# A change to a kernel

A Trainium2 kernel in Tile. Each change is traced through the code before it is run; then its result is given, and at the end why.

## The inputs

From the reference program:

~~~python
D_MODEL = 1024
BATCH = 1
SEQ = 512
DEPTH = 1
N_RET_HEADS = 8
RET_HEAD_DIM = D_MODEL // N_RET_HEADS
RET_WIDTH = N_RET_HEADS * RET_HEAD_DIM
RET_CHUNK = 128
ROPE_BASE = 10000.0
CONV_WIDTH = D_MODEL
CONV_GROUPS = 8
CONV_K = 3
FFN_HIDDEN = -(-8 * D_MODEL // (3 * 256)) * 256
EPS = 1e-6
N_MOD = 6
IN_SPLITS = [RET_WIDTH, RET_WIDTH, RET_WIDTH, RET_WIDTH,
             CONV_WIDTH, CONV_WIDTH, CONV_WIDTH,
             D_MODEL, D_MODEL]
IN_COLS = sum(IN_SPLITS)
kernel_name = "hybrid_retention_shortconv_block"
_drawn_inputs = setup_inputs
def setup_inputs(seed: int = 0) -> dict:
    key = jax.random.key(seed)
    ks = jax.random.split(key, 20)
    D = D_MODEL
    nrm = lambda k, shape, fan_in, s=1.0: s * jax.random.normal(k, shape, jnp.float32) * fan_in ** -0.5
    x = jax.random.normal(ks[0], (BATCH, SEQ, D), jnp.float32)
    c = jax.random.normal(ks[1], (BATCH, D), jnp.float32)
    positions = jnp.broadcast_to(jnp.arange(SEQ, dtype=jnp.int32)[None, :], (BATCH, SEQ))
    return {
        "x": x,
        "c": c,
        "positions": positions,
        "ada_w": nrm(ks[2], (DEPTH, D, N_MOD * D), D, 0.1),
        "ada_b": 0.02 * jax.random.normal(ks[3], (DEPTH, N_MOD * D), jnp.float32),
        "norm_mix_g": 1.0 + 0.02 * jax.random.normal(ks[4], (DEPTH, D), jnp.float32),
        "w_in": nrm(ks[5], (DEPTH, D, IN_COLS), D),
        "conv_w": nrm(ks[6], (DEPTH, CONV_K, CONV_WIDTH), CONV_K),
        "ret_w_out": nrm(ks[7], (DEPTH, RET_WIDTH, D), RET_WIDTH),
        "conv_w_out": nrm(ks[8], (DEPTH, CONV_WIDTH, D), CONV_WIDTH),
        "mix_w_out": nrm(ks[9], (DEPTH, D, D), D),
        "norm_ffn_g": 1.0 + 0.02 * jax.random.normal(ks[10], (DEPTH, D), jnp.float32),
        "ffn_w_gate": nrm(ks[11], (DEPTH, D, FFN_HIDDEN), D),
        "ffn_w_up": nrm(ks[12], (DEPTH, D, FFN_HIDDEN), D),
        "ffn_w_down": nrm(ks[13], (DEPTH, FFN_HIDDEN, D), FFN_HIDDEN),
        "final_norm_g": 1.0 + 0.02 * jax.random.normal(ks[14], (D,), jnp.float32),
    }
def setup_inputs(seed=0):
    import zlib
    import numpy as np
    out = dict(_drawn_inputs(seed))
    spreads = {}
    factors = {'ada_b': 3.287,
     'norm_mix_g': 8.0,
     'ret_w_out': 2.746,
     'norm_ffn_g': 64.0,
     'final_norm_g': 8.292}
    for name, (base, spread) in spreads.items():
        noise = np.random.default_rng([zlib.crc32(name.encode()), seed]).standard_normal(out[name].shape)
        drawn = base * np.exp(spread * noise) if base else spread * noise
        out[name] = __import__('jax').numpy.asarray(drawn.astype(out[name].dtype))
    for name, factor in factors.items():
        out[name] = (out[name] * factor).astype(out[name].dtype)
    return out
~~~

## The kernel

This version passes the check below.

~~~python
import math
from contextlib import ExitStack
import numpy as np
import concourse.bass as bass
import concourse.tile as tile
from concourse import mybir
from concourse.masks import make_identity
from concourse._compat import with_exitstack
F32 = mybir.dt.float32
F32R = mybir.dt.float32r
BF16 = mybir.dt.bfloat16
I32 = mybir.dt.int32
AF = mybir.ActivationFunctionType
ALU = mybir.AluOpType
AX = mybir.AxisListType
P = 128
S = 512
D = 1024
H = 8
KT = D // P
NT = S // P
FFN = 2816
NF = FFN // P
EPS = 1e-6
TWOPI = 2.0 * math.pi
MAGIC = 1.5 * 2.0**23
HALF = 0.4999999
COL = {n: i * D for i, n in enumerate(("q", "k", "v", "g", "b", "c", "u", "ga", "gb"))}
ADA = {n: i * D for i, n in enumerate(("sh_m", "sc_m", "gt_m", "sh_f", "sc_f", "gt_f"))}
def inv_two_pi_parts():
    from fractions import Fraction
    rest = Fraction("0.15915494309189533576888376337251436203445964574045644874766734405889679763")
    parts = []
    for _ in range(5):
        m, e = math.frexp(float(rest))
        p = math.ldexp(round(m * 4096), e - 12)
        parts.append(p)
        rest -= Fraction(p)
    return parts
class InTurn:
    def __init__(self, tc, engine):
        self.tc, self.engine, self.strict, self.last = tc, engine, False, None
    def __getattr__(self, name):
        op = getattr(self.engine, name)
        def run(*args, **kw):
            if self.strict and self.last is not None:
                with self.tc.issue_after(self.last.ins):
                    self.last = op(*args, **kw)
            else:
                self.last = op(*args, **kw)
            return self.last
        return run
@with_exitstack
def block_kernel(ctx, tc, x, c, positions, ada_w, ada_b, norm_mix_g, w_in, conv_w, ret_w_out,
                 conv_w_out, mix_w_out, norm_ffn_g, ffn_w_gate, ffn_w_up, ffn_w_down,
                 final_norm_g, inv_freq, decay, out):
    nc = tc.nc
    pe, vec, act, pool = (InTurn(tc, e) for e in (nc.tensor, nc.vector, nc.scalar, nc.gpsimd))
    mm, transpose = pe.matmul, pe.transpose
    cp = ctx.enter_context(tc.tile_pool(name="cp", bufs=1))
    hp = ctx.enter_context(tc.tile_pool(name="hp", bufs=1))
    wp = ctx.enter_context(tc.tile_pool(name="wp", bufs=4))
    tp = ctx.enter_context(tc.tile_pool(name="tp", bufs=32))
    sp = ctx.enter_context(tc.tile_pool(name="sp", bufs=4))
    ps = ctx.enter_context(tc.tile_pool(name="ps", bufs=4, space=bass.MemoryType.PSUM))
    def slot(name, dt=F32, shape=None):
        return tp.tile(shape or [P, S], dt, tag="slot", name=name)
    def scr(name, dt=F32, shape=None):
        return tp.tile(shape or [P, S], dt, tag="scr", bufs=12, name=name)
    def misc(name, dt=F32):
        return tp.tile([P, S], dt, tag="misc", bufs=6, name=name)
    def acc(name):
        return ps.tile([P, S], F32, tag="acc", bufs=4, name=name)
    def aux(name, shape=None):
        return ps.tile(shape or [P, S], F32, tag="aux", bufs=2, name=name)
    def pv(name):
        return ps.tile([P, S], F32, tag="pv", bufs=2, name=name)
    def load_raw(src, k0, nk, n0, nn, name):
        t = wp.tile([P, nk, nn], F32, tag="raw", bufs=3, name=name)
        with tc.issue_after(load_raw.last.ins):
            load_raw.last = nc.sync.dma_start(
                t, src[k0 * P:(k0 + nk) * P, n0:n0 + nn].rearrange("(k p) n -> p k n", p=P))
        return t
    def split(view, shape, name, eng=None):
        hi = wp.tile(shape, F32R, tag="hi", name=name + "_h")
        act.copy(hi, view)
        lo = wp.tile(shape, F32R, tag="lo", name=name + "_l")
        (eng or vec).tensor_tensor(lo, view, hi.bitcast(F32), ALU.subtract)
        return hi, lo
    def split_act(src, name, hi=None, lo=None, eng=None):
        hi = slot(name + "_h", F32R) if hi is None else hi
        lo = slot(name + "_l", F32R) if lo is None else lo
        act.copy(hi, src)
        (eng or vec).tensor_tensor(lo, src, hi.bitcast(F32), ALU.subtract)
        return hi, lo
    def mm3(o, wh, wl, xh, xl, first, last):
        mm(o, lhsT=wl, rhs=xh, start=first, stop=False)
        mm(o, lhsT=wh, rhs=xl, start=False, stop=False)
        mm(o, lhsT=wh, rhs=xh, start=False, stop=last)
    HS = S // 2
    c_sb = cp.tile([P, KT], F32, name="c_sb")
    nc.sync.dma_start(c_sb, c.rearrange("o (p k) -> (o p) k", p=P))
    rows = cp.tile([P, P], F32, name="rows")
    vec.memset(rows, 0.0)
    R_ADA, R_GM, R_GF, R_CW = 0, 48, 56, 64
    small = nc.gpsimd
    pool.strict = True
    eps_t = cp.tile([P, 1], F32, name="eps_t")
    pool.memset(eps_t, EPS)
    ident = cp.tile([P, P], F32, name="ident")
    make_identity(nc, ident)
    ones32 = cp.tile([P, P], F32, name="ones32")
    pool.memset(ones32, 1.0)
    pool.strict = False
    blk = cp.tile([P, P], F32, name="blk")
    posi = cp.tile([P, HS], I32, name="posi")
    ivf = cp.tile([P, 1], F32, name="ivf")
    with tc.issue_after(pool.last.ins):
        small.dma_start(rows[0:48], ada_b.rearrange("o (r p) -> (o r) p", p=P))
        small.dma_start(rows[48:56], norm_mix_g.rearrange("o (r p) -> (o r) p", p=P))
        small.dma_start(rows[56:64], norm_ffn_g.rearrange("o (r p) -> (o r) p", p=P))
        small.dma_start(rows[64:88], conv_w.rearrange("o t (r p) -> (o t r) p", p=P))
        for i in range(2):
            small.dma_start(posi[64 * i:64 * i + 64],
                            positions[0, HS * i:HS * (i + 1)].partition_broadcast(64))
        small.dma_start(ivf, inv_freq.rearrange("(f o) -> f o", o=1))
        pool.memset(blk, 0.0)
        pool.memset(blk[0:64, 0:64], 1.0)
        pool.memset(blk[64:128, 64:128], 1.0)
    x2 = x[0].rearrange("(t p) (h n) -> t h p n", p=P, n=S)
    cs = cp.tile([P, KT], F32, name="cs")
    act.activation(cs, c_sb, AF.Silu)
    warm = cp.tile([P, 1], F32, name="warm")
    with tc.issue_after(act.last.ins):
        act.activation(warm, eps_t, AF.Sqrt)
    blkr = cp.tile([P, P], F32R, name="blkr")
    onesr = cp.tile([P, P], F32R, name="onesr")
    vecs = []
    def rows_by_feature():
        tr = aux("tr_rows")
        transpose(tr[:, 0:P], rows, ident)
        vecs.append(cp.tile([P, P], F32, name="vecs"))
        act.copy(vecs[0], tr[:, 0:P])
    aw = ada_w[0].rearrange("(p k) n -> p k n", p=P)
    aw6 = ada_w[0].rearrange("(p k) (s n) -> p k s n", p=P, n=D)
    def ada_sum(pieces, n, name, a=None, k0=0):
        first = a is None
        if first:
            a = sp.tile([P, n], F32, tag="adaacc", bufs=2, name=f"acc_{name}")
        for k, piece in enumerate(pieces, k0):
            m = n // len(piece)
            for i, w in enumerate(piece):
                o = a[:, i * m:(i + 1) * m]
                if first and k == k0:
                    vec.tensor_scalar_mul(o, w, cs[:, k:k + 1])
                else:
                    vec.scalar_tensor_tensor(o, w, cs[:, k:k + 1], o, ALU.mult, ALU.add)
        return a
    mod = {}
    for f in ("m", "f"):
        mod["a_" + f] = cp.tile([P, KT], F32, name="a_" + f)
        mod["s_" + f] = cp.tile([P, KT], F32, name="s_" + f)
    ada_raw = {}
    def ada_load(f, j, n):
        s0 = 0 if f == "m" else 3
        cols = slice(j * P, (j + n) * P)
        pieces = []
        if n == 1:
            raw = wp.tile([P, KT, 2, P], F32, tag="raw", bufs=3, name=f"ada_{f}{j}")
            for k in range(0, KT, 4):
                for i in range(2):
                    load_raw.last = nc.sync.dma_start(raw[:, k:k + 4, i],
                                                      aw6[:, k:k + 4, s0 + i, cols])
            pieces = [[raw[:, k].rearrange("p s n -> p (s n)")] for k in range(KT)]
        else:
            for k in range(0, KT, 4):
                raw = wp.tile([P, 4, 2, n * P], F32, tag="raw", bufs=3, name=f"ada_{f}{j}_{k}")
                for q, i in ((q, i) for q in range(0, 4, 2) for i in range(2)):
                    load_raw.last = nc.sync.dma_start(raw[:, q:q + 2, i],
                                                      aw6[:, k + q:k + q + 2, s0 + i, cols])
                pieces += [[raw[:, q].rearrange("p s n -> p (s n)")] for q in range(4)]
        ada_raw[f, j] = pieces
    def mod_first(pt, pieces, k0):
        for k in range(k0, k0 + 4):
            for i in range(2):
                mm(pt[:, i:i + 1], lhsT=pieces[k][0][:, i * P:(i + 1) * P], rhs=cs[:, k:k + 1],
                   start=k == 0 and i == 0, stop=k == KT - 1 and i == 1)
    def mod_vecs(f, j, n, a=None, pt=None):
        if pt is None:
            pt = aux(f"mod_{f}{j}")
            a = ada_sum(ada_raw.pop((f, j)), 2 * n * P, f"{f}{j}") if a is None else a
            for i in range(2 * n):
                mm(pt[:, i:i + 1], lhsT=a[:, i * P:(i + 1) * P], rhs=ones32[:, 0:1],
                   start=True, stop=True)
        r0 = R_ADA + ADA["sc_" + f] // P + j
        r1 = R_ADA + ADA["sh_" + f] // P + j
        g0 = (R_GM if f == "m" else R_GF) + j
        av = mod["a_" + f][:, j:j + n]
        vec.tensor_tensor(av, pt[:, n:2 * n], vecs[0][:, r0:r0 + n], ALU.add)
        vec.scalar_tensor_tensor(av, av, 1.0, vecs[0][:, g0:g0 + n], ALU.add, ALU.mult)
        vec.tensor_tensor(mod["s_" + f][:, j:j + n], pt[:, 0:n], vecs[0][:, r1:r1 + n], ALU.add)
    def half_ss(part, s, h, name):
        junk = sp.tile([P, S], BF16, tag="junk", bufs=2, name=f"{name}_j{h}")
        act.activation(junk[:, 0:part.shape[-1]], part, AF.Square, accum_out=s[:, h:h + 1])
    def row_rstd(s, name):
        r = sp.tile([P, 1], F32, tag="rr", name=name + "_r")
        vec.tensor_tensor(r, s[:, 0:1], s[:, 1:2], ALU.add)
        act.activation(r, r, AF.Sqrt, scale=1.0 / D, bias=eps_t)
        vec.reciprocal(r, r)
        return r
    ang, angh, ah = misc("ang"), misc("angh", F32R), misc("ah")
    fr, fy, ft = misc("fr"), misc("fy"), misc("ft")
    ivp = inv_two_pi_parts()
    def to_frac(o, a, scale, n):
        yield vec.tensor_scalar(fy[:, 0:n], a, scale, MAGIC, ALU.mult, ALU.add)
        yield vec.tensor_scalar(fy[:, 0:n], fy[:, 0:n], 1.0, -MAGIC, ALU.mult, ALU.add)
        if scale != 1.0:
            yield vec.tensor_scalar(o, a, scale, 0.0, ALU.mult, ALU.add)
            a = o
        yield vec.tensor_tensor(o, a, fy[:, 0:n], ALU.subtract)
    def add_scaled(o, a, scale):
        return vec.scalar_tensor_tensor(o, a, scale, o, ALU.mult, ALU.add)
    def rotary_steps():
        yield vec.tensor_copy(ang[:, 0:HS], posi)
        yield vec.tensor_scalar(ang[:, 0:HS], ang[:, 0:HS], ivf, None, ALU.mult)
        yield vec.tensor_copy(angh[:, 0:HS], ang[:, 0:HS])
        yield vec.tensor_copy(ah[:, 0:HS], angh[:, 0:HS].bitcast(F32))
        yield vec.tensor_tensor(ah[:, HS:S], ang[:, 0:HS], ah[:, 0:HS], ALU.subtract)
        f = fr[:, 0:HS]
        yield from to_frac(fr, ah, ivp[0], S)
        yield from to_frac(fr, fr, 1.0, S)
        yield from to_frac(ft, ah, ivp[1], S)
        yield vec.tensor_tensor(fr, fr, ft, ALU.add)
        yield from to_frac(ft[:, 0:HS], ah[:, 0:HS], ivp[2], HS)
        yield vec.tensor_tensor(f, f, ft[:, 0:HS], ALU.add)
        yield vec.tensor_tensor(f, f, fr[:, HS:S], ALU.add)
        yield add_scaled(f, ah[:, HS:S], ivp[2])
        yield add_scaled(f, ah[:, 0:HS], ivp[3])
        yield add_scaled(f, ah[:, HS:S], ivp[3])
        yield add_scaled(f, ah[:, 0:HS], ivp[4])
        yield from to_frac(f, f, 1.0, HS)
        yield vec.tensor_scalar(fr[:, HS:S], f, 1.0, 0.25, ALU.mult, ALU.add)
        yield from to_frac(fr[:, HS:S], fr[:, HS:S], 1.0, HS)
        yield vec.tensor_scalar(fr, fr, HALF, -HALF, ALU.min, ALU.max)
    rot = rotary_steps()
    def rotary(n):
        for _, _ in zip(range(n), rot):
            pass
    wi = w_in[0]
    xs = [[None] * 2 for _ in range(NT)]
    w_raw = {}
    def x_load():
        for t in range(NT):
            xt = wp.tile([P, 2, S], F32, tag="hi", name=f"x_{t}")
            xs[t] = [xt[:, h] for h in range(2)] + [xt.rearrange("p h n -> p (h n)")]
            load_raw.last = nc.sync.dma_start(xs[t][2], x[0, t * P:(t + 1) * P, :])
    def w_load(k):
        for n in "cub":
            w_raw[n, k] = scr(f"w_{n}0_{k}", F32, [P, 2, 2 * P])
            load_raw.last = nc.sync.dma_start(
                w_raw[n, k], wi[k * P:(k + 2) * P, COL[n]:COL[n] + 2 * P].rearrange(
                    "(k p) n -> p k n", p=P))
    pe.strict = pool.strict = act.strict = vec.strict = True
    def busy(n):
        pt = aux("busy")
        for _ in range(n):
            mm(pt[:, 0:P], lhsT=ident, rhs=ident, start=True, stop=True)
    Hh = hp.tile([P, KT, S], F32R, tag="Hh", name="Hh")
    Hl = hp.tile([P, KT, S], F32R, tag="Hl", name="Hl")
    xT = [wp.tile([P, 2, S], F32, tag="lo", name=f"xT_{k}") for k in range(0, KT, 2)]
    ssq = sp.tile([P, NT], F32, tag="ssq", bufs=1, name="ssq")
    r4 = sp.tile([P, NT], F32, tag="r4", bufs=1, name="r4")
    txs = {}
    def x_squares(t):
        junk = scr(f"n1_{t}", BF16, [P, D])
        if t == 1:
            vec.scalar_tensor_tensor(junk, xs[t][2], 1.0, xs[t][2], ALU.mult, ALU.mult,
                                     accum_out=ssq[:, t:t + 1])
        else:
            act.activation(junk, xs[t][2], AF.Square, accum_out=ssq[:, t:t + 1])
        act.activation(r4[:, t:t + 1], ssq[:, t:t + 1], AF.Sqrt, scale=1.0 / D, bias=eps_t)
    def x_scaled(t):
        r = r4[:, t:t + 1]
        vec.reciprocal(r, r)
        vec.tensor_scalar_mul(xs[t][2], xs[t][2], r)
        for h in range(2):
            txs[t, h] = (pv if t == 2 else acc)(f"tx_{t}{h}").rearrange("p (k n) -> p k n", n=P)
            for k in range(4):
                transpose(txs[t, h][:, k], xs[t][h][:, k * P:(k + 1) * P], ident)
    def x_by_feature(t):
        for h in range(2):
            for q in range(2):
                o = xT[2 * h + q][:, :, t * P:(t + 1) * P]
                i = txs[t, h][:, 2 * q:2 * q + 2]
                if h:
                    vec.tensor_copy(o, i)
                else:
                    act.copy(o, i)
    x_load()
    ada_load("m", 0, 1)
    w_load(0)
    ada_load("m", 1, 1)
    ada_load("m", 2, 2)
    w_load(2)
    busy(16)
    x_squares(0)
    x_squares(1)
    x_scaled(0)
    x_scaled(1)
    x_squares(2)
    x_by_feature(0)
    x_scaled(2)
    x_squares(3)
    rows_by_feature()
    x_by_feature(1)
    mod0 = aux("mod_m0")
    pieces = ada_raw.pop(("m", 0))
    mod_first(mod0, pieces, 0)
    x_scaled(3)
    x_by_feature(2)
    x_by_feature(3)
    mod_first(mod0, pieces, 4)
    mod_vecs("m", 0, 1, pt=mod0)
    busy(8)
    grp = [(n, i) for n in "cub" for i in range(2)]
    gps = {}
    for i, g in enumerate(grp):
        gps[g] = acc(f"p_{g[0]}0{g[1]}") if i < 4 else pv(f"p_{g[0]}0{g[1]}")
    wt, raws = {}, {}
    hist = []
    hlast = []
    def w_hi(n, k):
        raws[n, k] = w_raw.pop((n, k))
        wt[n, k] = [slot(f"w_{n}0_{k}_{z}", F32R, [P, 2, 2 * P]) for z in "hl"]
        act.copy(wt[n, k][0], raws[n, k])
    def w_lo(n, k):
        hi, lo = wt[n, k]
        vec.tensor_tensor(lo, raws.pop((n, k)), hi.bitcast(F32), ALU.subtract)
    h32 = {}
    def h_hi(k):
        h32[k] = xT[k // 2][:, k % 2]
        av, sv = mod["a_m"][:, k:k + 1], mod["s_m"][:, k:k + 1]
        act.activation(h32[k], h32[k], AF.Identity, scale=av, bias=sv)
        hist.append(act.copy(Hh[:, k, :], h32[k]))
    def h_lo(k):
        hlast.append(vec.tensor_tensor(Hl[:, k, :], h32.pop(k), Hh[:, k, :].bitcast(F32),
                                       ALU.subtract))
    sums = {}
    def some_sums(j, n, k0, k1):
        if j < KT:
            part = ada_raw["m", j][k0:k1]
            sums[j] = ada_sum(part, 2 * n * P, f"m{j}", sums.get(j), k0)
    def products(k):
        ops = []
        for part in range(3):
            at = k == 0 and part == 0, k == KT - 1 and part == 2
            x = (Hl if part == 2 else Hh)[:, k, :]
            for n, i in grp:
                w = wt[n, k - k % 2][1 if part == 0 else 0][:, k % 2, :]
                ops.append((gps[n, i], w[:, i * P:(i + 1) * P], x, at, (n, i)))
        if k == KT - 1:
            ops.sort(key=lambda o: grp.index(o[4]))
        for o, w, x, (first, last), _ in ops:
            yield mm(o, lhsT=w, rhs=x, start=first, stop=last)
    def run(steps, n):
        for _, _ in zip(range(n), steps):
            pass
    w_hi("c", 0)
    w_hi("u", 0)
    w_lo("c", 0)
    h_hi(0)
    w_lo("u", 0)
    w_hi("b", 0)
    w_lo("b", 0)
    h_lo(0)
    act.copy(blkr, blk)
    act.copy(onesr, ones32)
    steps = products(0)
    run(steps, 12)
    some_sums(1, 1, 0, KT)
    mod_vecs("m", 1, 1, sums[1])
    h_hi(1)
    run(steps, 6)
    some_sums(2, 2, 0, 2)
    h_lo(1)
    for j in range(2, KT, 2):
        if j + 2 < KT:
            ada_load("m", j + 2, 2)
            w_load(j + 2)
        steps = products(j - 1)
        run(steps, 8)
        some_sums(j, 2, 4 if j > 2 else 2, KT)
        for n in "cub":
            w_hi(n, j)
        w_lo("c", j)
        w_lo("u", j)
        mod_vecs("m", j, 2, sums[j])
        w_lo("b", j)
        h_hi(j)
        run(steps, 10)
        some_sums(j + 2, 2, 0, 2)
        h_lo(j)
        run(products(j), 18)
        h_hi(j + 1)
        some_sums(j + 2, 2, 2, 4)
        h_lo(j + 1)
    run(products(KT - 1), 18)
    pe.strict = pool.strict = act.strict = vec.strict = False
    gate_w = {}
    def gate_split(p, i):
        if i == 0:
            gate_w[p] = load_raw(wi, 0, KT, COL["g"] + 2 * p * P, 2 * P, f"w_g{p}").rearrange(
                "p k (h e c) -> p k h e c", h=2, e=2)
        hi, lo = split(gate_w[p][:, :, :, i, :], [P, KT, 2, 64], f"w_g{p}{i}")
        gate_w[p, i] = [w.rearrange("p k h c -> p k (h c)") for w in (hi, lo)]
    first_v = []
    with tc.issue_after(hist[-1].ins), tc.issue_after(hlast[-1].ins):
        raw = load_raw(wi, 0, KT, COL["v"], 2 * P, "w_v0")
        for h in range(2):
            first_v.append(split(raw[:, 4 * h:4 * h + 4, :], [P, 4, 2 * P], f"w_v0{h}"))
    hist.append(act.last)
    with tc.issue_after(vec.last.ins):
        rotary(1)
    vec.strict = True
    rotary(99)
    vec.strict = False
    later = []
    def after(n, fn):
        later.append([n, fn])
    def tick():
        due = [e for e in later if e[0] <= 1]
        later[:] = [[n - 1, fn] for n, fn in later if n > 1]
        for _, fn in due:
            fn()
    conv_in = [None] * KT
    def conv_taps(p, i, pt, u, cv):
        vec.tensor_tensor(u, pt, u, ALU.mult)
        f = 2 * p + i
        cw = [vecs[0][:, R_CW + 8 * t + f:R_CW + 8 * t + f + 1] for t in range(3)]
        vec.tensor_scalar_mul(cv, u, cw[2])
        vec.scalar_tensor_tensor(cv[:, 1:S], u[:, 0:S - 1], cw[1], cv[:, 1:S], ALU.mult, ALU.add)
        vec.scalar_tensor_tensor(cv[:, 2:S], u[:, 0:S - 2], cw[0], cv[:, 2:S], ALU.mult, ALU.add)
    cv0 = []
    cc = [scr(f"c0{i}") for i in range(2)]
    for i in range(2):
        act.copy(cc[i], gps["c", i])
    for i in range(2):
        cv0.append(misc(f"cv{i}"))
        conv_taps(0, i, gps["u", i], cc[i], cv0[i])
    for i in range(2):
        vec.tensor_tensor(cv0[i], gps["b", i], cv0[i], ALU.mult)
    ropeC = cp.tile([P, S], F32, name="ropeC")
    ropeS = cp.tile([P, S], F32, name="ropeS")
    def rope_tables():
        for half in range(2):
            a0 = slice(half * 64, half * 64 + 64)
            for dup in range(2):
                o0 = slice(dup * 64, dup * 64 + 64)
                t0 = slice(half * HS, half * HS + HS)
                with tc.issue_after(hist[-1].ins):
                    act.activation(ropeC[o0, t0], fr[a0, HS:S], AF.Sin, scale=TWOPI)
                    act.activation(ropeS[o0, t0], fr[a0, 0:HS], AF.Sin,
                                   scale=TWOPI if dup == 0 else -TWOPI)
    def rope(pt, name):
        a = scr(name + "_a")
        b = scr(name + "_b")
        vec.tensor_tensor(a, pt, ropeC, ALU.mult)
        vec.tensor_tensor(b[0:64], pt[64:128], ropeS[64:128], ALU.mult)
        vec.tensor_tensor(b[64:128], pt[0:64], ropeS[0:64], ALU.mult)
        vec.tensor_tensor(a, a, b, ALU.add)
        return split_act(a, name)
    def value(pt, name, into, b):
        pt = pt.rearrange("p (q n) -> p q n", n=P)
        mean = sp.tile([P, NT], F32, tag="vm", name=name + "_m")
        vec.tensor_reduce(mean, pt, axis=AX.X, op=ALU.add)
        vec.tensor_scalar_mul(mean, mean, 1.0 / P)
        vc = scr(name + "_c", F32, [P, NT, P])
        vec.tensor_tensor(vc, pt, mean.unsqueeze(2).to_broadcast([P, NT, P]), ALU.subtract)
        into[b] = split_act(vc, name, slot(name + "_h", F32R, [P, NT, P]),
                            slot(name + "_l", F32R, [P, NT, P]))
    def value_proj(p, eng=None):
        ws = first_v
        if p:
            raw = load_raw(wi, 0, KT, COL["v"] + 2 * p * P, 2 * P, f"w_v{p}")
            ws = [split(raw[:, 4 * s:4 * s + 4, :], [P, 4, 2 * P], f"w_v{p}{s}", eng)
                  for s in range(2)]
        for b in range(2):
            pt = acc(f"p_v{p}{b}")
            for k in range(KT):
                wh, wl = (w[:, k % 4, :] for w in ws[k // 4])
                for t in range(2):
                    ts = slice((2 * b + t) * P, (2 * b + t + 1) * P)
                    o = pt[:, 2 * t * P:2 * (t + 1) * P]
                    mm(o, lhsT=Hl[:, k, ts], rhs=wh, start=k == 0 and t == 0, stop=False)
                    mm(o, lhsT=Hh[:, k, ts], rhs=wl, start=False, stop=False)
                    mm(o, lhsT=Hh[:, k, ts], rhs=wh, start=False, stop=k == KT - 1 and t == 1)
            yield b, pt
            tick()
    def fm_gemm(pt, wh, wl, Ah, Al, ts=slice(0, S)):
        for k in range(KT):
            xh, xl = (Ah[:, k, ts], Al[:, k, ts]) if Al is not None else Ah[k]
            kh, kl = (wh[k], wl[k]) if isinstance(wh, list) else (wh[:, k, :], wl[:, k, :])
            mm3(pt[:, ts], kh, kl, xh, xl, k == 0, k == KT - 1)
        return pt
    def proj(src, col, Ah, Al, name, eng=None):
        raw = load_raw(src, 0, KT, col, 2 * P, "w_" + name)
        for i in range(2):
            wh, wl = split(raw[:, :, i * P:(i + 1) * P], [P, KT, P], f"w_{name}{i}", eng)
            yield i, fm_gemm(acc(f"p_{name}{i}"), wh, wl, Ah, Al)
            tick()
    def gate_proj(p):
        for i in range(2):
            gate_split(p, i)
            wh, wl = gate_w.pop((p, i))
            yield i, fm_gemm(acc(f"p_g{p}{i}"), wh, wl, Hh, Hl)
            tick()
    ret_in = [None] * H
    def retention(p, kk, qq, vv, gg):
        dec, ys, sm = {}, {}, {}
        yh = [scr(f"y{p}_{e}") for e in range(2)]
        sqs = {}
        def scores(u):
            i, j = divmod(u, NT)
            n = S - j * P
            if j == 0:
                dec[i] = misc(f"dec{2 * p + i}")
                with tc.issue_after(load_raw.last.ins):
                    nc.sync.dma_start(dec[i], decay[2 * p + i])
            st = aux(f"st{p}_{u}")
            mm3(st[:, 0:n], kk[i][0][:, j * P:(j + 1) * P], kk[i][1][:, j * P:(j + 1) * P],
                qq[i][0][:, j * P:], qq[i][1][:, j * P:], True, True)
            s32 = scr(f"sm{p}_{u}")
            vec.tensor_tensor(s32[:, 0:n], st[:, 0:n], dec[i][:, 0:n], ALU.mult)
            sh, sl = scr(f"sh{p}_{u}", F32R), scr(f"sl{p}_{u}", F32R)
            sm[u] = split_act(s32[:, 0:n], "", sh[:, 0:n], sl[:, 0:n])
        def values(u):
            i, j = divmod(u, NT)
            if j == 0:
                ys[i] = pv(f"y{p}{i}")
            vh, vl = (v[:, 2 * (j % 2) + i, :] for v in vv[j // 2])
            mm3(ys[i][:, j * P:], vh, vl, sm[u][0], sm[u][1], j == 0, j == NT - 1)
            if j == NT - 1:
                for e in range(2):
                    act.copy(yh[e][64 * i:64 * i + 64], ys[i][64 * e:64 * e + 64])
        def squares():
            sq = [scr(f"sq{p}{e}") for e in range(2)]
            for e in range(2):
                act.activation(sq[e], yh[e], AF.Square)
            vec.tensor_tensor(sq[0], sq[0], sq[1], ALU.add)
            sqs[0] = split_act(sq[0], "", scr(f"sq{p}_h", F32R), scr(f"sq{p}_l", F32R))
        rstd = [None]
        def variance():
            var = aux(f"var{p}")
            mm(var, lhsT=blkr, rhs=sqs[0][1], start=True, stop=False)
            mm(var, lhsT=blkr, rhs=sqs[0][0], start=False, stop=True)
            rstd[0] = scr(f"rstd{p}")
            act.activation(rstd[0], var, AF.Sqrt, scale=1.0 / P, bias=eps_t)
            vec.reciprocal(rstd[0], rstd[0])
            for e in range(2):
                yn = scr(f"yn{p}{e}")
                vec.tensor_tensor(yn, yh[e], gg[e], ALU.mult)
                vec.tensor_tensor(yn, yn, rstd[0], ALU.mult)
                ret_in[2 * p + e] = split_act(yn, f"ri{2 * p + e}")
        def step(u):
            if u < 8:
                scores(u)
            if u >= 1:
                values(u - 1)
        for u in range(9):
            after(2 + u, lambda u=u: step(u))
        after(11, squares)
        after(12, variance)
    for p in range(H // 2):
        kk, qq, vv, gg = {}, {}, {}, {}
        for i, pt in value_proj(p, pool if p == 1 else None):
            value(pt, f"v{p}{i}", vv, i)
        if p == 0:
            rope_tables()
        for i, pt in proj(wi, COL["k"] + 2 * p * P, Hh, Hl, f"k{p}"):
            kk[i] = rope(pt, f"k{p}{i}")
        for i, pt in proj(wi, COL["q"] + 2 * p * P, Hh, Hl, f"q{p}"):
            qq[i] = rope(pt, f"q{p}{i}")
        retention(p, kk, qq, vv, gg)
        for i, pt in gate_proj(p):
            gg[i] = slot(f"g{p}{i}")
            act.activation(gg[i], pt, AF.Silu)
    for i in range(2):
        conv_in[i] = split_act(cv0[i], f"ci{i}")
    for p in range(1, KT // 2):
        cc, uu = {}, {}
        for i, pt in proj(wi, COL["c"] + 2 * p * P, Hh, Hl, f"c{p}"):
            cc[i] = scr(f"c{p}{i}")
            act.copy(cc[i], pt)
        for i, pt in proj(wi, COL["u"] + 2 * p * P, Hh, Hl, f"u{p}"):
            uu[i] = scr(f"cv{2 * p + i}")
            conv_taps(p, i, pt, cc[i], uu[i])
        for i, pt in proj(wi, COL["b"] + 2 * p * P, Hh, Hl, f"b{p}"):
            vec.tensor_tensor(uu[i], pt, uu[i], ALU.mult)
            conv_in[2 * p + i] = split_act(uu[i], f"ci{2 * p + i}")
    def ret_out(p):
        raw = wp.tile([P, KT, 2 * P], F32, tag="raw", bufs=3, name=f"w_ya{p}")
        src = ret_w_out[0, :, 2 * p * P:2 * (p + 1) * P].rearrange(
            "(q h e c) n -> h e c q n", h=2, e=2, c=64)
        dst = raw.rearrange("p (q e) n -> p e q n", e=2)
        for h in range(2):
            for e in range(2):
                load_raw.last = nc.sync.dma_start(dst[64 * h:64 * h + 64, e], src[h, e])
        for i in range(2):
            wh, wl = split(raw[:, :, i * P:(i + 1) * P], [P, KT, P], f"w_ya{p}{i}")
            yield i, fm_gemm(acc(f"p_ya{p}{i}"), wh, wl, ret_in, None)
            tick()
    m_a = [None] * KT
    merged = [None] * KT
    for p in range(KT // 2):
        sg = {}
        for i, pt in proj(wi, COL["ga"] + 2 * p * P, Hh, Hl, f"ga{p}"):
            sg[i] = scr(f"sga{p}{i}")
            act.activation(sg[i], pt, AF.Sigmoid)
        for i, pt in ret_out(p):
            vec.tensor_tensor(sg[i], pt, sg[i], ALU.mult)
            m_a[2 * p + i] = sg[i]
        ada_load("f", 2 * p, 2)
        mod_vecs("f", 2 * p, 2)
    gate = {}
    def gate_vec(name):
        gate[name] = [misc(f"{name}_{h}") for h in range(2)]
        for h in range(2):
            with tc.issue_after(load_raw.last.ins):
                nc.sync.dma_start(
                    gate[name][h],
                    ada_b[0, ADA[name] + h * S:ADA[name] + (h + 1) * S].partition_broadcast(P))
        parts = {}
        def summed(j):
            raw = wp.tile([P, KT, 2 * P], F32, tag="raw", bufs=3, name=f"ada_{name}{j}")
            col = ADA[name] + 2 * j * P
            load_raw.last = nc.sync.dma_start(raw, aw[:, :, col:col + 2 * P])
            a = ada_sum([[raw[:, k]] for k in range(KT)], 2 * P, f"{name}{j}")
            gh = sp.tile([P, 2 * P], F32R, tag="gh", bufs=1, name=f"gh_{name}{j}")
            gl = sp.tile([P, 2 * P], F32R, tag="gl", bufs=1, name=f"gl_{name}{j}")
            parts[j] = split_act(a, "", gh, gl)
        def spread(j):
            gh, gl = parts.pop(j)
            pt = aux(f"gp_{name}{j}")
            mm(pt[:, 0:2 * P], lhsT=onesr, rhs=gl, start=True, stop=False)
            mm(pt[:, 0:2 * P], lhsT=onesr, rhs=gh, start=False, stop=True)
            gv = gate[name][j // 2][:, (j % 2) * 2 * P:(j % 2 + 1) * 2 * P]
            vec.tensor_tensor(gv, gv, pt[:, 0:2 * P], ALU.add)
        for j in range(4):
            after(2 * j + 1, lambda j=j: summed(j))
            after(2 * j + 2, lambda j=j: spread(j))
    for p in range(KT // 2):
        sg = {}
        for i, pt in proj(wi, COL["gb"] + 2 * p * P, Hh, Hl, f"gb{p}"):
            sg[i] = scr(f"sgb{p}{i}")
            act.activation(sg[i], pt, AF.Sigmoid)
        for i, pt in proj(conv_w_out[0], 2 * p * P, conv_in, None, f"yb{p}"):
            f = 2 * p + i
            vec.tensor_tensor(sg[i], pt, sg[i], ALU.mult)
            vec.tensor_tensor(sg[i], sg[i], m_a[f], ALU.add)
            merged[f] = split_act(sg[i], f"mg{f}")
        if p == 0:
            gate_vec("gt_m")
    def tm_gemm(src, acts, k0, nk, h, groups, early, name, cut=False):
        ws = []
        for kc in range(0, nk, 4):
            m = min(4, nk - kc)
            raw = load_raw(src, k0 + kc, m, h * S, S, f"w_{name}{h}_{kc}")
            for s in range(0, m, 2):
                ws.append(split(raw[:, s:s + 2, :], [P, 2, S], f"w_{name}{h}_{kc + s}"))
        parts = [(t, slice(0, S)) for t in range(NT)]
        if cut:
            parts[-1:] = [(NT - 1, slice(i * HS, (i + 1) * HS)) for i in range(2)]
        def one(k, i):
            t, cs = parts[i]
            wh, wl = ws[k // 2][0][:, k % 2, cs], ws[k // 2][1][:, k % 2, cs]
            ah, al = acts[k]
            ts = slice(t * P, (t + 1) * P)
            o = groups[i][:, cs]
            mm(o, lhsT=al[:, ts], rhs=wh, start=k == 0, stop=False)
            mm(o, lhsT=ah[:, ts], rhs=wl, start=False, stop=False)
            mm(o, lhsT=ah[:, ts], rhs=wh, start=False, stop=k == nk - 1)
        for k in range(early):
            for i in range(len(parts)):
                one(k, i)
        for i, part in enumerate(parts):
            for k in range(early, nk):
                one(k, i)
            yield part if cut else part[0]
    x1 = [[slot(f"x1_{t}_{h}") for h in range(2)] for t in range(NT)]
    with tc.issue_after(load_raw.last.ins):
        for t in range(NT):
            for h in range(2):
                nc.sync.dma_start(x1[t][h], x2[t, h])
    def add_gated(t, h, pt, g, cs=slice(0, S)):
        d = scr(f"dx_{g}{t}{h}_{cs.start}")[:, cs]
        vec.tensor_tensor(d, pt[:, cs], gate[g][h][:, cs], ALU.mult)
        vec.tensor_tensor(x1[t][h][:, cs], x1[t][h][:, cs], d, ALU.add)
    Gh = hp.tile([P, KT, S], F32R, tag="Hh", name="Gh")
    Gl = hp.tile([P, KT, S], F32R, tag="Hl", name="Gl")
    ss2 = [sp.tile([P, 2], F32, tag="ss", name=f"n2s_{t}") for t in range(NT)]
    def norm2(t):
        r = row_rstd(ss2[t], f"n2_{t}")
        xn = []
        for h in range(2):
            xn.append(scr(f"xn2_{t}{h}"))
            vec.tensor_scalar_mul(xn[h], x1[t][h], r)
        def rest():
            ts = slice(t * P, (t + 1) * P)
            for h in range(2):
                tx = aux(f"tx2_{t}{h}", [P, 4, P])
                for k in range(4):
                    nc.tensor.transpose(tx[:, k, :], xn[h][:, k * P:(k + 1) * P], ident)
                ks = slice(4 * h, 4 * h + 4)
                h32 = scr(f"h232_{t}{h}", F32, [P, 4, P])
                for k in range(4):
                    q = slice(4 * h + k, 4 * h + k + 1)
                    if k % 2:
                        act.activation(h32[:, k, :], tx[:, k, :], AF.Identity,
                                       scale=mod["a_f"][:, q], bias=mod["s_f"][:, q])
                    else:
                        vec.tensor_scalar(h32[:, k, :], tx[:, k, :], mod["a_f"][:, q],
                                          mod["s_f"][:, q], ALU.mult, ALU.add)
                act.copy(Gh[:, ks, ts], h32)
                vec.tensor_tensor(Gl[:, ks, ts], h32, Gh[:, ks, ts].bitcast(F32), ALU.subtract)
        after(1, rest)
    early_w = []
    raw = load_raw(ffn_w_gate[0], 0, KT, 0, 2 * P, "w_fg0")
    for i in range(2):
        wh, wl = [], []
        for k in range(0, KT, 4):
            h, l = split_act(raw[:, k:k + 4, i * P:(i + 1) * P], "",
                             slot(f"w_fg0{i}_{k}h", F32R, [P, 4, P]),
                             slot(f"w_fg0{i}_{k}l", F32R, [P, 4, P]))
            wh += [h[:, q, :] for q in range(4)]
            wl += [l[:, q, :] for q in range(4)]
        early_w.append((wh, wl))
    for h in range(2):
        groups = [acc(f"mix{h}_{t}") for t in range(NT)]
        for t in tm_gemm(mix_w_out[0], merged, 0, KT, h, groups, 4 if h == 0 else 0, "mix"):
            tick()
            add_gated(t, h, groups[t], "gt_m")
            half_ss(x1[t][h], ss2[t], h, f"n2_{t}")
            if h == 1:
                norm2(t)
    def first_ffn():
        ws, pts = list(early_w), [acc(f"p_fg0{i}") for i in range(2)]
        raw = load_raw(ffn_w_up[0], 0, KT, 0, 2 * P, "w_fu0")
        for i in range(2):
            ws.append(split(raw[:, :, i * P:(i + 1) * P], [P, KT, P], f"w_fu0{i}", pool))
            pts.append(acc(f"p_fu0{i}"))
        for half in range(2):
            for i in range(4):
                fm_gemm(pts[i], ws[i][0], ws[i][1], Gh, Gl, slice(half * HS, half * HS + HS))
                if half == 0 and i == 0:
                    tick()
                if half == 1 and i >= 2:
                    yield i - 2, pts[i - 2], pts[i]
    def swiglu(col):
        if col == 0:
            for i, pg, pu in first_ffn():
                g = scr(f"fg{col}_{i}")
                act.activation(g, pg, AF.Silu)
                vec.tensor_tensor(g, pu, g, ALU.mult)
                yield split_act(g, f"fa{i}")
            return
        gg = {}
        for i, pt in proj(ffn_w_gate[0], col, Gh, Gl, f"fg{col}"):
            gg[i] = scr(f"fg{col}_{i}")
            act.activation(gg[i], pt, AF.Silu)
        for i, pt in proj(ffn_w_up[0], col, Gh, Gl, f"fu{col}"):
            vec.tensor_tensor(gg[i], pt, gg[i], ALU.mult)
            yield split_act(gg[i], f"fa{col}_{i}")
    o2 = out[0].rearrange("(t p) (h n) -> t h p n", p=P, n=S)
    ss3 = [sp.tile([P, 3], F32, tag="ss3", name=f"nfs_{t}") for t in range(NT)]
    PARTS = ((0, 12), (12, 10))
    for part, (f0, nf) in enumerate(PARTS):
        af = []
        for q in range(nf // 2):
            af += swiglu((f0 + 2 * q) * P)
            if part == 0 and q == 2:
                gate_vec("gt_f")
        for h in range(2):
            groups = [acc(f"dn{part}{h}_{t}") for t in range(NT)]
            if part == 1 and h == 0:
                fg = [misc(f"fg_{i}") for i in range(2)]
                for i in range(2):
                    with tc.issue_after(load_raw.last.ins):
                        nc.sync.dma_start(
                            fg[i], final_norm_g[i * S:(i + 1) * S].partition_broadcast(P))
            if part == 0 or h == 0:
                for t in tm_gemm(ffn_w_down[0], af, f0, nf, h, groups, nf - 4, f"dn{part}"):
                    add_gated(t, h, groups[t], "gt_f")
                    if part == 1:
                        half_ss(x1[t][h], ss3[t], h, f"nf_{t}")
                        vec.tensor_tensor(x1[t][h], x1[t][h], fg[h], ALU.mult)
                continue
            groups.append(aux("dn_last"))
            xg = {}
            for t, cs in tm_gemm(ffn_w_down[0], af, f0, nf, h, groups, nf - 6, f"dn{part}", True):
                add_gated(t, h, groups[NT if cs.start else t], "gt_f", cs)
                half_ss(x1[t][h][:, cs], ss3[t], 1 + cs.start // HS, f"nf_{t}")
                if cs.start == 0:
                    xg[t] = scr(f"xg_{t}")
                else:
                    vec.tensor_tensor(ss3[t][:, 1:2], ss3[t][:, 0:1], ss3[t][:, 1:2], ALU.add)
                vec.tensor_tensor(xg[t][:, cs], x1[t][h][:, cs], fg[h][:, cs], ALU.mult)
                if cs.stop < S:
                    continue
                r = row_rstd(ss3[t][:, cs.start // HS:], f"nf_{t}")
                for i in (1, 0):
                    o = scr(f"o_{t}{i}")
                    if i:
                        vec.tensor_scalar_mul(o, xg[t], r)
                    else:
                        act.mul(o, x1[t][0], r)
                    nc.sync.dma_start(o2[t, i], o)
_INS = ["x", "c", "positions", "ada_w", "ada_b", "norm_mix_g", "w_in", "conv_w", "ret_w_out",
        "conv_w_out", "mix_w_out", "norm_ffn_g", "ffn_w_gate", "ffn_w_up", "ffn_w_down",
        "final_norm_g"]
def shape_constants():
    e = np.arange(0, P, 2, dtype=np.float32) / np.float32(P)
    inv_freq = np.float32(1) / np.power(10000.0, e.astype(np.float64)).astype(np.float32)
    lg = np.log(1.0 - 2.0 ** (-5.0 - np.arange(H))).astype(np.float32).astype(np.float64)
    rel = np.arange(S)[None, :] - np.arange(P)[:, None]
    dec = np.exp(lg[:, None, None] * np.maximum(rel, 0)[None]) * (rel >= 0)[None] * P**-0.5
    return np.tile(inv_freq, 2), dec.astype(np.float32)
def kernel(**inputs):
    import concourse.bacc as bacc
    from concourse.bass_utils import run_bass_kernel_spmd
    nc = bacc.Bacc("TRN2", target_bir_lowering=False, num_devices=1)
    arrays, args = {}, []
    given = {n: np.ascontiguousarray(inputs[n]) for n in _INS}
    given["inv_freq"], given["decay"] = shape_constants()
    for name, a in given.items():
        arrays[f"in_{name}_dram"] = a
        args.append(nc.dram_tensor(f"in_{name}_dram", a.shape, mybir.dt.from_np(a.dtype),
                                   kind="ExternalInput").ap())
    args.append(nc.dram_tensor("out_0_dram", (1, S, D), F32, kind="ExternalOutput").ap())
    with tile.TileContext(nc) as tc:
        block_kernel(tc, *args)
    r = run_bass_kernel_spmd(nc, [arrays], core_ids=[0])
    return r.results[0]["out_0_dram"]
~~~

## The check

Each version is built for the chip and then run in the instruction-level simulator with its race detector on. The run must end, and the outputs must be finite and agree with the reference within bounds. A version can fail by a data race, a semaphore race, a deadlock, NaN or inf, wrong values, a read of memory that it has not written, or a refusal by the build. The simulator fills memory that was never written with NaN and refuses most reads of bytes that still belong to an earlier tile. Tile gives a tile its slot at its first write; tiles of one tag take their slots in the order in which the code first writes them, while other ready work may be reordered; a deadlock over slots is found when the kernel is built.

## Change 1, to the kernel above

~~~diff
--- before.py
+++ after.py
@@ -55,7 +55,8 @@
                  conv_w_out, mix_w_out, norm_ffn_g, ffn_w_gate, ffn_w_up, ffn_w_down,
                  final_norm_g, inv_freq, decay, out):
     nc = tc.nc
-    pe, vec, act, pool = (InTurn(tc, e) for e in (nc.tensor, nc.vector, nc.scalar, nc.gpsimd))
+    pe, vec, act, pool, sync = (InTurn(tc, e) for e in (nc.tensor, nc.vector, nc.scalar, nc.gpsimd,
+                                                        nc.sync))
     mm, transpose = pe.matmul, pe.transpose
     cp = ctx.enter_context(tc.tile_pool(name="cp", bufs=1))
     hp = ctx.enter_context(tc.tile_pool(name="hp", bufs=1))
@@ -99,7 +100,7 @@
         mm(o, lhsT=wh, rhs=xh, start=False, stop=last)
     HS = S // 2
     c_sb = cp.tile([P, KT], F32, name="c_sb")
-    nc.sync.dma_start(c_sb, c.rearrange("o (p k) -> (o p) k", p=P))
+    sync.dma_start(c_sb, c.rearrange("o (p k) -> (o p) k", p=P))
     rows = cp.tile([P, P], F32, name="rows")
     vec.memset(rows, 0.0)
     R_ADA, R_GM, R_GF, R_CW = 0, 48, 56, 64
@@ -169,14 +170,14 @@
             raw = wp.tile([P, KT, 2, P], F32, tag="raw", bufs=3, name=f"ada_{f}{j}")
             for k in range(0, KT, 4):
                 for i in range(2):
-                    load_raw.last = nc.sync.dma_start(raw[:, k:k + 4, i],
+                    load_raw.last = sync.dma_start(raw[:, k:k + 4, i],
                                                       aw6[:, k:k + 4, s0 + i, cols])
             pieces = [[raw[:, k].rearrange("p s n -> p (s n)")] for k in range(KT)]
         else:
             for k in range(0, KT, 4):
                 raw = wp.tile([P, 4, 2, n * P], F32, tag="raw", bufs=3, name=f"ada_{f}{j}_{k}")
                 for q, i in ((q, i) for q in range(0, 4, 2) for i in range(2)):
-                    load_raw.last = nc.sync.dma_start(raw[:, q:q + 2, i],
+                    load_raw.last = sync.dma_start(raw[:, q:q + 2, i],
                                                       aw6[:, k + q:k + q + 2, s0 + i, cols])
                 pieces += [[raw[:, q].rearrange("p s n -> p (s n)")] for q in range(4)]
         ada_raw[f, j] = pieces
@@ -253,14 +254,14 @@
         for t in range(NT):
             xt = wp.tile([P, 2, S], F32, tag="hi", name=f"x_{t}")
             xs[t] = [xt[:, h] for h in range(2)] + [xt.rearrange("p h n -> p (h n)")]
-            load_raw.last = nc.sync.dma_start(xs[t][2], x[0, t * P:(t + 1) * P, :])
+            load_raw.last = sync.dma_start(xs[t][2], x[0, t * P:(t + 1) * P, :])
     def w_load(k):
         for n in "cub":
             w_raw[n, k] = scr(f"w_{n}0_{k}", F32, [P, 2, 2 * P])
-            load_raw.last = nc.sync.dma_start(
+            load_raw.last = sync.dma_start(
                 w_raw[n, k], wi[k * P:(k + 2) * P, COL[n]:COL[n] + 2 * P].rearrange(
                     "(k p) n -> p k n", p=P))
-    pe.strict = pool.strict = act.strict = vec.strict = True
+    pe.strict = pool.strict = act.strict = vec.strict = sync.strict = True
     def busy(n):
         pt = aux("busy")
         for _ in range(n):
@@ -300,8 +301,6 @@
     ada_load("m", 0, 1)
     w_load(0)
     ada_load("m", 1, 1)
-    ada_load("m", 2, 2)
-    w_load(2)
     busy(16)
     x_squares(0)
     x_squares(1)
@@ -321,6 +320,8 @@
     x_by_feature(3)
     mod_first(mod0, pieces, 4)
     mod_vecs("m", 0, 1, pt=mod0)
+    ada_load("m", 2, 2)
+    w_load(2)
     busy(8)
     grp = [(n, i) for n in "cub" for i in range(2)]
     gps = {}
@@ -405,7 +406,7 @@
         some_sums(j + 2, 2, 2, 4)
         h_lo(j + 1)
     run(products(KT - 1), 18)
-    pe.strict = pool.strict = act.strict = vec.strict = False
+    pe.strict = pool.strict = act.strict = vec.strict = sync.strict = False
     gate_w = {}
     def gate_split(p, i):
         if i == 0:
~~~

### Trace

**Step 1. The hunks.**
- Hunk 1: `nc.sync` gets an `InTurn` wrapper named `sync`.
- Hunk 2: the `c_sb` load goes through `sync`, which sets `sync.last`.
- Hunk 3: both DMA lines of `ada_load` go through `sync` (tag `raw`, `bufs=3`).
- Hunk 4: `x_load` (tag `hi`, 4 slots) and `w_load` (tag `scr`, `bufs=12`) go through `sync`, and `sync.strict = True`.
- Hunks 5 and 6: `ada_load("m", 2, 2)` and `w_load(2)` move from before `busy(16)` to after `mod_vecs("m", 0, 1, pt=mod0)`.
- Hunk 7: `sync.strict` is cleared with the others.

**Step 2. The wrapper.** `run` returns `self.last`, the instruction, so `load_raw.last.ins` still resolves. At the first strict DMA, `sync.last` is the `c_sb` load, so the edge points backwards in trace order. No operand, shape or engine changes. `load_raw` and `ret_out` keep `nc.sync`.

**Step 3. The strict sync chain.** The order is now:
c_sb, x_0..x_3, ada_m0 (4 DMAs), w0 (3), ada_m1 (4), ada_m2_0 and ada_m2_4 (4 each), w2 (3), then at j=2 ada_m4_0, ada_m4_4, w4, and at j=4 ada_m6_0, ada_m6_4, w6. At j=6, `j + 2 < KT` is false and nothing loads.
A DMA that waits for a slot now holds every later DMA. A cycle needs a slot whose release depends on something traced later, or on a DMA behind the waiting one.

**Step 4. Tag `raw`, 3 slots.** The write order is m0, m1, m2_0, m2_4, m4_0, m4_4, m6_0, m6_4.
- m2_4 is the fourth tile and needs m0 free. The readers of m0 are `mod_first(mod0, pieces, 0)` and `mod_first(mod0, pieces, 4)`, both traced before the moved load. They depend on `cs`, `mod0`, the x work and, by strict PE order, the transpose of `rows`, none of which needs a DMA at or behind m2_4 in the chain.
- m4_0 (top of j=2) needs m1 free. `some_sums(1, 1, 0, KT)` reads it before the loop.
- m4_4 (top of j=2) needs m2_0 free. m2_0 holds pieces k=0..3. `some_sums(2, 2, 0, 2)` reads k=0,1 before the loop. `some_sums(j, 2, 4 if j > 2 else 2, KT)` at j=2 reads k=2..7, so k=2,3 are read after m4_4 in trace order.

This last point is a release traced after the waiting write. Step 5 follows it.

**Step 5. Does m4_4 close a cycle?** m4_4 waits on the vec instructions of `some_sums(2, 2, 2, 8)` for k=2,3. Their vec predecessors include `h_lo(1)`, `some_sums(2, 2, 0, 2)`, `mod_vecs("m", 1, ...)`, `some_sums(1, 1, 0, KT)`, `h_lo(0)` and `w_lo(*, 0)`. These need m1, m2_0, w0 and PE work traced before the loop. None needs m4_4 or w4. The k=4..7 part needs m2_4, which is ahead in the chain.
w4 sits behind m4_4, and its first reader is `w_hi(n, 4)` at j=4. The reads of m4 begin at `some_sums(4, 2, 0, 2)`, after the releasing sum on vec. The wait resolves.

**Step 6. Middle and last trips.** At the top of j=4 the live tiles are m4_0 and m4_4.
- m6_0 needs m2_4 free, which was read fully in j=2.
- m6_4 needs m4_0 free. Its k=0,1 and k=2,3 were read by `some_sums(j + 2, 2, 0, 2)` and `some_sums(j + 2, 2, 2, 4)` in j=2.
- After the loop, `w_v0` needs m4_4 free, read by `some_sums(4, 2, 4, 8)`. It is issued after `load_raw.last`, the w6 "b" DMA.

Every release here lies earlier in the trace.

**Step 7. Tag `scr`, 12 slots.** The old write order was w0 ×3, w2 ×3, n1_0..3, w4 ×3, w6 ×3. The new order is w0 ×3 (1–3), n1_0..3 (4–7), w2 ×3 (8–10), w4 ×3 (11–13), w6 ×3 (14–16).
- Tile 13 needs one release. The `junk` tiles have only their writer, and the w0 tiles are read by `w_hi` and `w_lo` before the loop.
- Tiles 14–16 need four releases, and seven are available by then.

Same-tag first writes follow code order, so w2 is written after `n1_3`, the Square in `x_squares(3)`. That instruction follows `x_by_feature(0)` on act and depends on x DMAs only. In the old position under a strict queue, w2 would have sat behind m2_4, with the junk writes behind w2 and `mod_first(..., 4)` behind them on PE. That would be a cycle. The move removes it, because the junk writes now follow only w0, which stands ahead of every waiting DMA.

**Step 8. w0 ahead of the junk writes.** `n1_0` follows the w0 DMAs, which follow x_0..3 and m0. Tag `hi` has 4 slots for 4 x tiles, and m0 takes a free `raw` slot. Nothing in that prefix waits for a slot.

**Step 9. Names before the first read.**
- `ada_raw["m", 2]` is first read at `some_sums(2, 2, 0, 2)`, after the moved load.
- `w_raw[n, 2]` is popped in `w_hi(n, 2)` inside the loop.
- Between the old and new positions only `ada_raw.pop(("m", 0))` touches these dictionaries.
- `load_raw.last` is first read after the loop.

Each DMA is traced before its readers, so Tile records the read-after-write dependency. Each raw tile is written whole: q ∈ {0, 2} and i ∈ {0, 1} cover `[P, 4, 2, 256]`.

**Step 10. Slot reuse and completion.** The Trainium skill, page "DMA: Bandwidth & Descriptors", states that completion is not FIFO per issuing engine. The new edges fix issue order only, and no read relies on them. A reused slot is written after the release of its former tile, which depends on all accessors. The change adds no explicit semaphore and removes no wait.

**Step 11. Later uses of `sync`.** `ada_load("f", 2 * p, 2)` runs with `sync.strict` false and issues as before. It stores `sync.last` and `load_raw.last` and adds no edge.

**Step 12. PSUM and space.** No PSUM tile is added or moved. The `aux` order remains busy, tr_rows, mod_m0, busy. No `start` flag changes. Tile shapes and `bufs` are the same, so the totals are unchanged.

**Step 13. Other edges on the sync chain.** `tc.issue_after(self.last.ins)` only binds instructions on the same engine, and each block holds one DMA. The same form is already written in `load_raw`; here each target is the immediately preceding sync DMA in the trace, so these edges alone form a line.

**Step 14. Weighing.** The only fault class in reach is a deadlock over slots under the strict queue. The riskiest access is the first write of `ada_m4_4`, whose slot is freed by reads traced later. `some_sums(j, 2, 4 if j > 2 else 2, KT)` closes it, since that line needs nothing at or behind m4_4 in the chain. The wait of m2_4 on m0 is closed by placing the load after `mod_first(mod0, pieces, 4)`. The arithmetic is untouched. The version is expected to pass.

Verdict before the run: it passes the check (chance of passing: 90 in 100).

### Result

The version passed the check. It also gave the right result on a Trainium2 chip.

## Why change 1 passed

A near version deadlocked:

~~~text
DeadlockException: Deadlock detected!
Tile ada_m2_4_152 (needed by I-153, InstDMACopy from kernel.py::48) is waiting for a slot of tag 'raw' of pool 'wp' (bufs=3); all of that tag's slots are held by ada_m0_131, ada_m1_142, ada_m2_0_147.
If the tiles on a line above must be live at the same time, raise bufs= for their tag or give some of them another tag.
  line 840, in kernel: with tile.TileContext(nc) as tc:
~~~

From that version to this one:

~~~diff
--- before.py
+++ after.py
@@ -302,6 +302,4 @@
     w_load(0)
     ada_load("m", 1, 1)
-    ada_load("m", 2, 2)
-    w_load(2)
     busy(16)
     x_squares(0)
@@ -323,4 +321,6 @@
     mod_first(mod0, pieces, 4)
     mod_vecs("m", 0, 1, pt=mod0)
+    ada_load("m", 2, 2)
+    w_load(2)
     busy(8)
     grp = [(n, i) for n in "cub" for i in range(2)]
~~~

The easiest place to break was the first write of `ada_m2_4`. Tag `raw` has `bufs=3` and this is its fourth tile. With `sync.strict` set, every later DMA waits behind it. It holds because `ada_load("m", 2, 2)` and `w_load(2)` now stand after `mod_first(mod0, pieces, 4)`, the last reader of `ada_m0`, which needs no DMA behind `ada_m2_4`.

The near version left both loads before `busy(16)`. Its message names `ada_m2_4_152` (I-153) waiting on `raw`, held by `ada_m0_131`, `ada_m1_142` and `ada_m2_0_147`. It does not name the rest of the cycle. The likely cycle is as follows. The three `w_load(2)` DMAs are chained behind `ada_m2_4`. They write `scr` tiles, and so do the `junk` writes of `x_squares`. By the check's rule that tiles of one tag are first written in code order, `junk` waits for those DMAs. `x_scaled` needs `r4`, and strict PE puts `mod_first` behind its transposes. The `some_sums` that free the other two holders sit behind the same work on strict vec.

The original kernel has the early order too. There these DMAs carry no `issue_after` edge, so `w_load(2)` can issue while `ada_m2_4` waits.

The rules are the strict chain (code), the tag order (check) and the slot count (code and message). The chip result comes from its own run.

The trace in hindsight. The forecast was right. Step 7 decided it: it traced the cycle of the old position, and the near version's message shows that slot wait.

Two statements in step 7 are false. "seven are available by then": w6 loads at j=4, after the three w2 tiles were read at j=2, so ten. "depends on x DMAs only": by tag order `n1_3` also follows the w0 DMAs, as step 8 states for `n1_0`. Step 6 also errs in "At the top of j=4 the live tiles are m4_0 and m4_4": the reads of `ada_m4_0` (k=0..3) all stand in j=2, as its own bullet on m6_4 says, so only `ada_m4_4` still has reads to come there. None of these changes the outcome.

Step 14 ranked `ada_m4_4` riskiest; the near version's build message points at `ada_m2_4`. The clean build settles that the `ada_m4_4` wait closes no cycle. No step rested on left-out lines.

To carry over. When a DMA queue is forced into program order, find each load that exceeds its tag's `bufs` and check that the reads freeing a slot need no DMA queued behind it. Include dependencies that arise only because a later load shares a tag with a compute tile written after it.
